# A change to a kernel

A Trainium2 kernel in raw Bass. Each change is traced through the code before it is run; then its result is given, and at the end why.

## The inputs

From the reference program:

~~~python
D_MODEL = 1024
BATCH = 1
SEQ = 256
DEPTH = 2
SC_GROUPS = 8
SC_WIDTH = 512
SC_WIDTH_CONV = 3
CF_GROUPS = 8
CF_WIDTH = 512
CF_WIDTH_CONV = 31
EV_IN = 3 * SC_WIDTH + 2 * CF_WIDTH
EV_OUT_IN = SC_WIDTH + CF_WIDTH
LRU_HEADS = 8
LRU_WIDTH = 512
LRU_BLOCK = LRU_WIDTH // LRU_HEADS
LRU_CONV = 4
LRU_C = 8.0
DIL_PATTERNS = ((128, 1), (512, 4), (2048, 16))
N_DIL_GROUPS = len(DIL_PATTERNS)
DIL_HEADS = 4
DIL_HEAD_DIM = 64
DIL_OUT = DIL_HEADS * DIL_HEAD_DIM
DIL_QKV = N_DIL_GROUPS * DIL_OUT
ATTN_BLOCK = 128
OD_IN = 2 * LRU_WIDTH + 3 * DIL_QKV
OD_OUT_IN = LRU_WIDTH + DIL_OUT
D_FF = 2816
FFN_CONV = 3
N_EVEN = (DEPTH + 1) // 2
N_ODD = DEPTH // 2
EPS = 1e-6
MIX_WIDTH = D_MODEL
POOL_WIDTH = MIX_WIDTH // 2
POOL_WINDOWS = (2, 4, 8, 16)
POOL_GROUPS = len(POOL_WINDOWS)
POOL_GC = POOL_WIDTH // POOL_GROUPS
N_HEADS = 4
QK_NOPE = 128
QK_ROPE = 64
V_HEAD = 128
QK_HEAD = QK_NOPE + QK_ROPE
MLA_WIDTH = N_HEADS * V_HEAD
Q_LORA = 384
KV_LORA = 256
Q_BLOCK = 128
def setup_inputs(seed=0):
    out = dict(first_inputs(seed))
    for name, value in second_inputs(seed + 1).items():
        if name != "x":
            out[name + "_2"] = value
    return out
def setup_inputs(seed=0):
    import zlib
    import numpy as np
    out = dict(_drawn_inputs(seed))
    spreads = {}
    factors = {'ev_cf_conv_b': 4.728,
     'ev_cf_ln_b': 8.0,
     'od_lru_conv_b': 3.863,
     'od_lru_ba': 32.679,
     'od_lru_bx': 8.0,
     'od_q_norm_g': 8.0,
     'od_k_norm_g': 8.0,
     'ffn_conv_b': 8.0,
     'ada_b_2': 6.86,
     'ffn1_norm_2': 8.0,
     'mix_norm_2': 6.043,
     'pool_scale_2': 6.293,
     'q_a_norm_2': 8.0,
     'kv_a_norm_2': 8.0,
     'ffn2_norm_2': 8.0}
    for name, (base, spread) in spreads.items():
        noise = np.random.default_rng([zlib.crc32(name.encode()), seed]).standard_normal(out[name].shape)
        drawn = base * np.exp(spread * noise) if base else spread * noise
        out[name] = __import__('jax').numpy.asarray(drawn.astype(out[name].dtype))
    for name, factor in factors.items():
        out[name] = (out[name] * factor).astype(out[name].dtype)
    return out
~~~

## The kernel

This version passes the check below. Parts that the changes do not touch are left out, as marked.

~~~python
from contextlib import ExitStack
import concourse.bass as bass
from concourse import mybir
F32 = mybir.dt.float32
F32R = mybir.dt.float32r
BF16 = mybir.dt.bfloat16
I32 = mybir.dt.int32
ALU = mybir.AluOpType
ACT = mybir.ActivationFunctionType
AX = mybir.AxisListType
P = 128
D = 1024
S = 256
KD = D // P
F = 2816
FB = 256
NFB = F // FB
EPS = 1e-6
RW = S + 2
# ... lines 20 to 62 left out
def place_params():
    cols, groups, used = {}, [[]], 0
# ... lines 65 to 73 left out
        cols[e[0]] = g * P + P - free[g]
        free[g] -= e[3]
    return cols, len(free), [P - f for f in free]
PCOL, NPG, PG_ROWS = place_params()
CONST = {}
# ... lines 79 to 85 stand in the diff
NCONST = const_layout()
def constants():
    import numpy as np
    c = np.zeros((P, NCONST), np.float32)
    def put(name, v):
        a, n = CONST[name]
        c[:v.shape[0], a:a + n] = v.reshape(v.shape[0], n)
# ... lines 93 to 115 left out
    e = np.zeros((P, 4, 16), np.float32)
    for g in range(4):
        w = 2 ** (g + 1)
        e[:, g] = (w / np.minimum(np.arange(16) + 1, w)).astype(np.float32)
# ... lines 120 to 125 stand in the diff
class Steps:
    def __init__(self, eng, sem):
        self.eng, self.sem, self.n = eng, sem, 0
    def mark(self, ins):
        ins.then_inc(self.sem, 1)
        self.n += 1
        return self.n
    def wait(self, n):
        self.eng.wait_ge(self.sem, n)
# ... lines 135 to 144 left out
U0, NUNITS = stream()
FFNS = ["ffn0", "ffn1", "fa0", "fb0", "fa1", "fb1"]
# ... lines 147 to 161 left out
NORMS = ["mix0", "ffn0", "mix1", "ffn1", "fa0", "w0", "fb0", "fa1", "w1", "fb1", "final"]
ADA_SUMS = {"ffn0": 4, "ffn1": 3, "fa0": 4, "fb0": 3, "fa1": 4}
ADA_GAP = {"od": 4, "fa0": 3, "w0": 4, "fa1": 3, "w1": 4}
AC_AT = {"ffn0": 0, "ffn1": 0, "fa0": 1536, "fb0": 0, "fa1": 1536}
ADA_FROM = dict(zip(ADA_GAP, ADA_SUMS))
ADA, ADA_AT, _a = {}, {}, 0
# ... lines 168 to 174 left out
def two_pi_parts():
    import math
    parts, rest = [], TWO_PI
    for _ in range(3):
        e = math.floor(math.log2(rest)) - 7
        part = math.floor(rest / 2.0 ** e) * 2.0 ** e
# ... lines 181 to 183 left out
def build(nc, A, const, out):
    ctx = ExitStack()
    with ctx:
        def sb(name, shape, dt=F32):
            return ctx.enter_context(nc.sbuf_tensor(name, shape, dt))
        def sem(name):
            return ctx.enter_context(nc.semaphore(name))
# ... lines 191 to 194 left out
        X = sb("X", [P, KD, S])
# ... lines 196 to 198 left out
        Z = sb("Z", [P, 6720])
        WK = sb("WK", [P, 4608])
        FX = sb("FX", [P, KD * RW], F32R)
        XH = FX[:].rearrange("p (k s) -> p k s", s=RW)
        XL = sb("XL", [P, KD, S], F32R)
        FP = [FX[:, KD * RW - 1024:], FX[:, 0:1024]]
        FH = [f[:, 0:512].rearrange("p (k s) -> p k s", s=S) for f in FP]
# ... lines 206 to 211 stand in the diff
        GM = sb("GM", [P, 6, KD])
        HG = sb("HG", [P, 4, KD])
        CA = sb("CA", [P, KD])
        SM = sb("SM", [P, 48])
# ... lines 216 to 218 left out
        RS = sb("RS", [P, 512])
# ... lines 220 to 222 left out
        PS = ctx.enter_context(nc.psum_tensor("PS", [P, 8, 512], F32))
        def bank(i, a=0, n=512, rows=slice(0, P)):
            return PS[rows, i, a:a + n]
        def banks(i, n):
            return PS[:, i:i + n, :].rearrange("p b c -> p (b c)")
        def cn(name, rows=P):
            a, n = CONST[name]
            return CN[0:rows, a:a + n]
        def pc(name, i=0, n=1):
            return PR[:, PCOL[name] + i:PCOL[name] + i + n]
        def cols(t, a, n, w=S):
            return t[:, a:a + n * w].rearrange("p (t s) -> p t s", s=w)
        def pairs(ap, w=S):
            return ap.rearrange("p (t s) -> p t s", s=w)
        def over(ap, n):
            return ap.unsqueeze(1).to_broadcast([ap.shape[0], n, ap.shape[1]])
        mask = cn("mask").rearrange("p (g k) -> p g k", g=3)
        x_in, const_in, par_in, pos_in = sem("x_in"), sem("const_in"), sem("par_in"), sem("pos_in")
        raw_in = [sem(f"raw_in{i}") for i in range(RAW)]
        hi_done = sem("hi_done")
        split_done = sem("split_done")
        w_used = sem("w_used")
        ada_in = [sem(f"ada_in{i}") for i in range(ADA_RING)]
# ... lines 246 to 251 stand in the diff
        sq_ready = sem("sq_ready")
        stat, root = sem("stat"), sem("root")
        t_ready = sem("t_ready")
        hh_ready, h_ready = sem("hh_ready"), sem("h_ready")
        hr_ready, lr_ready = sem("hr_ready"), sem("lr_ready")
        acc = sem("acc")
        g_copy, g_sum = sem("g_copy"), sem("g_sum")
        u_copy, u_sum = sem("u_copy"), sem("u_sum")
        g_first = sem("g_first")
        g_tap = sem("g_tap")
        g_act = sem("g_act")
        f_ready = sem("f_ready")
        fh_ready, fl_ready = sem("fh_ready"), sem("fl_ready")
        z_out = sem("z_out")
        o_done = sem("o_done")
        events = {}
        def ev(name):
            if name not in events:
                events[name] = sem("ev_" + name)
            return events[name]
        EV = {"U": 0, "V": 1144, "A": 2168, "B": 3192, "C": 4216, "P": 5240}
# ... lines 273 to 329 left out
        def _(sp):
# ... lines 331 to 392 left out
            for b in range(NB):
                sp.wait_ge(ev("o_sb"), 2 * (b + 1))
                sp.dma_start(out[0].rearrange("(b p) d -> b p d", p=P)[b],
                             Z[:, b * D:(b + 1) * D]).then_inc(o_done, 16)
            sp.wait_ge(o_done, 16 * NB)
        @block.gpsimd
        def _(pool):
            pool.memset(ZB[:], 0.0).then_inc(ev("zeros"), 1)
# ... lines 401 to 408 left out
            pool.dma_start(PW[:], A["pool_w_2"][0].rearrange("g c d -> c g d")).then_inc(aux_in[1], 16)
            pool.wait_ge(ev("pool_full"), 1)
            pool.dma_start(PW[:], A["pool_w_2"][1].rearrange("g c d -> c g d")).then_inc(aux_in[2], 16)
        @block.tensor
        def _(pe):
            mm = pe.matmul
# ... lines 415 to 443 stand in the diff
                order = [(k, a, b) for k in range(k_tiles) for a, b in ((0, 0), (0, 1), (1, 0))]
                if fill:
# ... lines 446 to 452 left out
            def paired(bk, lhs, k_tiles, fill=None):
                if fill:
                    for k in range(k_tiles):
                        if k % 2 == 0:
                            pe.wait_ge(hh_ready, FILL[fill] + k // 2 + 1)
                        for a in (0, 1):
                            mm(bank(bk, 0, S), lhsT=lhs(a, k), rhs=HH[:, k, :], start=k == 0 and a == 0, stop=False,
                               skip_group_check=True)
                    for k in range(k_tiles):
                        if k % 2 == 0:
                            pe.wait_ge(h_ready, FILL[fill] + k // 2 + 1)
                        last = mm(bank(bk, S, S), lhsT=lhs(0, k), rhs=HL[:, k, :], start=k == 0, stop=k == k_tiles - 1,
                                  skip_group_check=True)
                    return last
                for k in range(k_tiles):
                    mm(pairs(bank(bk)), lhsT=lhs(0, k), rhs=HP[:, k], start=k == 0, stop=False, skip_group_check=True)
                    last = mm(bank(bk, 0, S), lhsT=lhs(1, k), rhs=HH[:, k, :], start=False, stop=k == k_tiles - 1,
                              skip_group_check=True)
                return last
            def weights(n, k_tiles, off=0):
                pe.wait_ge(split_done, n + 1 + 6 * off)
# ... lines 474 to 489 stand in the diff
                    if t % 2 == 0:
                        pe.wait_ge(sq_ready, 4 * v + t // 2 + 1)
                    last = mm(bank(7, 0, S), lhsT=cn("ones"), rhs=cols(WK, 0, KD)[:, t, :],
                              start=t == 0, stop=t == KD - 1)
                last.then_inc(stat, 1)
# ... lines 495 to 505 left out
            def ffn(f, name):
                n0, fb = U0[FFNS[f]], f * NFB
                shift = name not in ("ffn0", "ffn1")
                def between():
                    norm(name)
                    for i in range(4):
                        mm(pairs(bank(i), P), lhsT=ZB[:], rhs=over(ZB[:], 4), start=True, stop=False,
                           skip_group_check=True)
# ... lines 514 to 518 left out
                def down(n, par, j, off=0, ends=False):
                    w = weights(n, 2, off)
                    pe.wait_ge(fl_ready, j + (fb + 2))
                    for m in range(KD):
                        last = product(bank(m // 2, (m % 2) * S, S), lambda p, k: w(p, k, m * P, P),
                                       lambda p, k: F[p][par][:, k, :], 2, first=False)
# ... lines 525 to 538 stand in the diff
                    for b in range(2):
                        pe.wait_ge(g_sum, 2 * i + (fb + b + 1))
# ... lines 541 to 589 left out
            for g in range(NPG):
                r = PG_ROWS[g]
                last = pe.transpose(bank(4 + g // 4, (g % 4) * P, r), WK[0:r, g * P:(g + 1) * P], cn("ident")[0:r, 0:r])
# ... lines 593 to 604 stand in the diff
                last = mm(bank(7, 0, S), lhsT=cn("ones"), rhs=cols(Z, 1144, 4)[:, t, :], start=t == 0, stop=t == 3)
            last.then_inc(ev("ln_sum"), 1)
# ... lines 607 to 613 left out
            def qk_stat(i):
                pe.wait_ge(z_out, 10 + 4 + i + 1)
                if i:
                    pe.wait_ge(ev("qk_root"), i)
                mm(bank(7), lhsT=cn("headones"), rhs=WK[:, (i % 2) * 512:(i % 2 + 1) * 512],
                   start=True, stop=True).then_inc(ev("qk_stat"), 1)
            first_units(U0["od_in"], "mix1")
            for u in range(2, 13):
# ... lines 622 to 629 stand in the diff
                        if t >= 2:
                            pe.wait_ge(ev("lru_tanh"), t - 1)
# ... lines 632 to 637 stand in the diff
            scores, turn, values = attend("dil", 0, rounds)
            pe.wait_ge(ev("qk_n"), 6)
            pe.wait_ge(z_out, 23)
# ... lines 641 to 650 left out
                project(U0["od_out"] + u, u, k_tiles=6, fill="y_od" if u == 0 else None)
            ffn(1, "ffn1")
# ... lines 653 to 660 stand in the diff
                        pe.wait_ge(ev("mq_sq"), 3 * l + 3)
                        for a, c, k in ((0, 0, 3), (3, S, 2)):
                            for t in range(k):
# ... lines 664 to 670 stand in the diff
                        pe.wait_ge(h_ready, FILL[f"cqn{l}"] + 1)
                    hq = lambda p, k: H[p][:, k, :]
# ... lines 673 to 677 left out
                pe.wait_ge(ev("pool_in"), 2 * l + 2)
                for h in range(QH):
# ... lines 680 to 685 stand in the diff
                last.then_inc(w_used, 1)
                pe.wait_ge(ev("q_out"), 3 * l + 3)
                pe.wait_ge(ada_out, ADA[f"w{l}"] + ADA_GAP[f"w{l}"])
                mm(bank(6), lhsT=cn("rot"), rhs=Z[:, ML["QR"]:ML["QR"] + 512], start=True, stop=True)
                mm(bank(0, 0, S), lhsT=cn("krdup", 64), rhs=Z[0:64, ML["KX"]:ML["KX"] + S], start=True, stop=True)
                mm(bank(0, S, S), lhsT=cn("krrot", 64), rhs=Z[0:64, ML["KX"]:ML["KX"] + S], start=True,
# ... lines 692 to 714 left out
            for b in range(NB):
                for h in range(2):
                    for t in range(4):
                        if b == 0:
                            pe.wait_ge(t_ready, 4 * NORMS.index("final") + (4 * h + t) // 2 + 1)
# ... lines 720 to 722 left out
        def _(act):
            A_ = act.activation
            act.dma_start(CN[:], const).then_inc(const_in, 16)
            for name, src, index, rows in param_rows():
# ... lines 727 to 730 left out
                dst = WK[r:r + rows, g * P:(g + 1) * P]
                if name in ("qng", "kng"):
                    for h in range(2):
                        act.dma_start(dst[:, 64 * h:64 * h + 64], v.unsqueeze(0)).then_inc(par_in, 16)
# ... lines 735 to 737 left out
                act.dma_start(dst, v.rearrange("(t p) -> t p", p=P)).then_inc(par_in, 16)
            act.dma_start(RS[:, S:2 * S].bitcast(I32), A["positions_2"].to_broadcast([P, S])).then_inc(pos_in, 16)
# ... lines 740 to 748 left out
            def raw(name, c, gain, shift=None, after=None):
                act.wait_ge(x_ready, 4 * NORMS.index(name) + c + 1)
                if after is not None and c == 2:
                    act.wait_ge(w_used, after)
                if gain is not None:
                    if shift is not None and c in (0, 2):
                        A_(XH[:, 2 * c:2 * c + 4, S:RW], SH[:, shift, 2 * c:2 * c + 4, :], ACT.Copy)
# ... lines 756 to 762 stand in the diff
                    hi(deferred)
                act.wait_ge(stat, v + 1)
                A_(RT[:, 0:S], bank(7, 0, S), ACT.Sqrt, scale=1.0 / D, bias=cn("eps")).then_inc(root, 1)
                if name == "final":
                    return
                for c in range(4):
                    act.wait_ge(t_ready, 4 * v + c + 1)
                    if shift is None:
                        A_(HH[:, 2 * c:2 * c + 2, :], T[:, 2 * c:2 * c + 2, :], ACT.Copy).then_inc(hh_ready, 1)
                    else:
                        for t in (2 * c, 2 * c + 1):
                            last = A_(HH[:, t, :], T[:, t, :], ACT.Identity, bias=MOD[:, shift + t:shift + t + 1])
                        last.then_inc(hh_ready, 1)
            def fill(chunks, ready):
                for c in range(chunks):
                    ready(c)
                    A_(HH[:, 2 * c:2 * c + 2, :], T[:, 2 * c:2 * c + 2, :], ACT.Copy).then_inc(hh_ready, 1)
# ... lines 780 to 784 left out
            def ffn(f):
                n0, fb, conv = U0[FFNS[f]], f * NFB, f < 2
                def part(j, par, ng, nu, nd, off=0):
                    C = WK[:, par * 512:(par + 1) * 512]
                    G = WK[:, 1024 + par * 512:1536 + par * 512]
                    E = WK[:, 2048 + par * 512:2560 + par * 512]
                    act.wait_ge(w_used, ng + 1 + 6 * off)
                    if not (isinstance(j, int) and j == 0):
                        act.wait_ge(f_ready, j + fb)
                    start = isinstance(j, int) and j == 0
                    if not start:
                        A_(pairs(E), PS[:, 4:6, S:], ACT.Copy).then_inc(g_copy, 1)
                    if conv:
                        act.wait_ge(g_sum, j + (fb + 1))
                        for m in range(2):
                            c = PCOL[f"fcw{f}"] + 2 * 22 + m
                            b = PCOL[f"fcb{f}"] + m
                            last = A_(C[:, m * S:(m + 1) * S], E[:, m * S:(m + 1) * S], ACT.Identity,
                                      scale=PR[:, bass.ds(2 * j + c, 1)], bias=PR[:, bass.ds(2 * j + b, 1)])
                        last.then_inc(g_first, 1)
                    hi(ng + 3, off)
                    if conv:
                        act.wait_ge(g_tap, 4 * j + (4 * fb + 4))
                    else:
                        act.wait_ge(g_sum, j + (fb + 1))
                    if start and not conv:
                        for m in range(2):
                            last = A_(C[:, m * S:(m + 1) * S], C[:, m * S:(m + 1) * S], ACT.Silu, bias=BI[:, m:m + 1])
                        last.then_inc(g_act, 1)
                    else:
                        A_(C, C, ACT.Silu).then_inc(g_act, 1)
                    act.wait_ge(w_used, nu + 1 + 6 * off)
                    if not start:
                        act.wait_ge(fl_ready, j + fb)
                        A_(pairs(G), PS[:, 6:8, S:], ACT.Copy).then_inc(u_copy, 1)
                    hi(nu + 3, off)
                    act.wait_ge(f_ready, j + (fb + 2))
                    A_(FP[par][:, 0:512], G, ACT.Copy).then_inc(fh_ready, 1)
                    if nd is not None:
                        hi(nd + 3, off)
# ... lines 825 to 914 left out
            for u in range(13):
# ... lines 916 to 919 left out
                elif u < 4:
                    if u == 2:
                        act.wait_ge(z_out, 12)
                    A_(Z[:, OD["G"] + 512 * (u - 2):][:, 0:512], b, ACT.Gelu_apprx_tanh).then_inc(z_out, 1)
# ... lines 924 to 930 stand in the diff
                    A_(WK[:, (i % 2) * 512:(i % 2 + 1) * 512], b, ACT.Square).then_inc(z_out, 1)
                else:
                    A_(cols(Z, OD["V"], 2, QKV)[:, :, 256 * (u - 10):256 * (u - 9)], pairs(b),
                       ACT.Copy).then_inc(z_out, 1)
# ... lines 935 to 941 left out
                if u == 5:
                    act.wait_ge(ev("lru_decay"), 4)
                    A_(WK[:, 2048:3072], T[:, 4:8, :].rearrange("p t s -> p (t s)"), ACT.Sqrt).then_inc(ev("lru_sqrt"), 1)
                if 5 <= u <= 10:
# ... lines 946 to 949 left out
                    A_(RT[:], bank(7), ACT.Sqrt, bias=cn("eps")).then_inc(ev("qk_root"), 1)
            rounds = dilated_rounds()
            exps, turned = softmax("dil", 0, rounds)
            def taken(r):
# ... lines 954 to 957 left out
                A_(T[:, 4 + t:4 + t + n, rd["b"] * P:(rd["b"] + 1) * P],
                   PS[:, 7, t * P:(t + n) * P].rearrange("p (t s) -> p t s", s=P), ACT.Copy).then_inc(ev("dil_taken"), 1)
# ... lines 960 to 975 left out
            norm("ffn1", deferred=U0["ffn1"] + 2)
            ffn(1)
            for l in range(2):
# ... lines 979 to 984 stand in the diff
                for c in range(4):
                    raw(f"w{l}", c, gain(1), 3 * l + 1, after=U0[f"fa{l}"] + 33)
                norm(f"w{l}", shift=m0 + 24, deferred=U0[f"w_in{l}"] + 2)
                n0 = U0[f"w_in{l}"]
                for u in range(5):
                    act.wait_ge(w_used, n0 + u + 1)
                    b = bank(u)
                    if u < 2:
# ... lines 993 to 998 left out
                        A_(WK[:, 512 * u:512 * (u + 1)], Z[:, ML["C"] + 512 * u:][:, 0:512], ACT.Square).then_inc(ev("mq_sq"), 1)
                    elif u == 2:
                        A_(Z[:, ML["C"] + 1024:][:, 0:S], b[:, 0:S], ACT.Copy).then_inc(ev("mq_out"), 1)
                        A_(WK[:, 1024:1280], b[:, 0:S], ACT.Square).then_inc(ev("mq_sq"), 1)
                        A_(Z[0:64, ML["KX"]:ML["KX"] + S], PS[0:64, 2, S:2 * S], ACT.Copy)
                    else:
                        A_(cols(Z, ML["U"], 4, 16 + S)[:, 2 * (u - 3):2 * (u - 2), 16:], pairs(b),
                           ACT.Copy).then_inc(ev("pool_in"), 1)
                    hi(n0 + u + 3)
                act.wait_ge(ev("mq_stat"), l + 1)
                A_(RT[:, 0:S], bank(7, 0, S), ACT.Sqrt, scale=1.0 / 384, bias=cn("eps"))
                A_(RT[:, S:2 * S], bank(7, S, S), ACT.Sqrt, scale=1.0 / 256, bias=cn("eps")).then_inc(ev("mq_root"), 1)
# ... lines 1011 to 1018 stand in the diff
                A_(Z[:, ML["QN"] + 512:ML["QN"] + 1024], bank(2), ACT.Copy).then_inc(ev("q_out"), 1)
                A_(Z[:, ML["QR"]:ML["QR"] + 512], bank(1), ACT.Copy).then_inc(ev("q_out"), 1)
                hi(nq + 4)
                act.wait_ge(w_used, nq + 3)
                for b in range(NB):
                    A_(Z[:, ML["V"] + 512 * b:][:, 0:512], bank(5 + 2 * b), ACT.Copy).then_inc(ev("v_out"), 1)
# ... lines 1025 to 1027 left out
                def taken(r):
                    rd = rounds[r]
                    act.wait_ge(ev("mla_o"), 2 * l + r + 1)
                    A_(T[:, 4:8, r * P:(r + 1) * P], pairs(bank(rd["o"]), P), ACT.Copy).then_inc(ev("mla_taken"), 1)
# ... lines 1032 to 1049 left out
            for b in range(NB):
                act.wait_ge(ev("out_turned"), 2 * b + 1)
                A_(Z[:, b * D:b * D + 512], bank(2 * b), ACT.Copy).then_inc(ev("o_sb"), 1)
                act.wait_ge(ev("out_turned"), 2 * b + 2)
                A_(Z[:, b * D + 512:(b + 1) * D], bank(2 * b + 1), ACT.Copy).then_inc(ev("o_sb"), 1)
        @block.vector
        def _(dve):
            own = Steps(dve, dv)
            tt, ts, stt = dve.tensor_tensor, dve.tensor_scalar, dve.scalar_tensor_tensor
            def lo(n, off=0):
                if n >= NUNITS:
                    return
                dve.wait_ge(hi_done, n + 1 + 6 * off)
                for dst, src in parts_of(n):
                    last = tt(dst(wl), src, dst(wh).bitcast(F32), ALU.subtract)
# ... lines 1065 to 1073 stand in the diff
                dve.wait_ge(x_ready, at)
# ... lines 1075 to 1084 stand in the diff
                own.link(dve.reciprocal(RS[:, 0:S], RT[:, 0:S]))
                def chunk(c):
                    dve.wait_ge(x_ready, 4 * v + c + 1)
                    for t in (2 * c, 2 * c + 1):
                        last = stt(T[:, t, :], X[:, t, :], gain(t), RS[:, 0:S], ALU.mult, ALU.mult)
                    last.then_inc(t_ready, 1)
                def rest(c):
                    dve.wait_ge(hh_ready, FILL[name] + c + 1)
                    dve.wait_ge(t_ready, 4 * v + c + 1)
                    if shift is None:
                        tt(HL[:, 2 * c:2 * c + 2, :], T[:, 2 * c:2 * c + 2, :], HH[:, 2 * c:2 * c + 2, :].bitcast(F32),
                           ALU.subtract).then_inc(h_ready, 1)
                    else:
                        for t in (2 * c, 2 * c + 1):
                            last = stt(HL[:, t, :], T[:, t, :], MOD[:, shift + t:shift + t + 1],
                                       HH[:, t, :].bitcast(F32), ALU.add, ALU.subtract)
                        last.then_inc(h_ready, 1)
                chunk(0)
                chunk(1)
                if name == "final":
                    chunk(2)
                    chunk(3)
                    return
                rest(0)
                chunk(2)
                rest(1)
                chunk(3)
                rest(2)
                rest(3)
# ... lines 1114 to 1119 left out
            def residual(i, gate):
                if gate is None:
                    x = X[:, 2 * i:2 * i + 2, :]
                    tt(x, pairs(bank(i)), x, ALU.add).then_inc(x_ready, 1)
                    return
                for t in (2 * i, 2 * i + 1):
                    last = stt(X[:, t, :], bank(i, (t % 2) * S, S), gate(t), X[:, t, :], ALU.mult, ALU.add)
                last.then_inc(x_ready, 1)
            def out_units(n0, name, gain, gate=None):
# ... lines 1129 to 1138 stand in the diff
                total, w = Z[:, bass.ds(off * D + at_z, D)], ada[:, k % ADA_RING]
                if k == 0:
                    ins = ts(total, w, CA[:, 0:1], None, ALU.mult)
                else:
                    dve.wait_ge(ada_sum, KD * off + step)
                    ins = stt(total, w, CA[:, k:k + 1], total, ALU.mult, ALU.add)
                ins.then_inc(ada_sum, 1)
            def ffn(f, name, gain, gate=None, after_first=None):
                n0, fb, conv = U0[FFNS[f]], f * NFB, f < 2
                fc = f * (NFB - 1)
                sums = ADA_SUMS.get(FFNS[f], 0)
                def part(j, par, ng, nu, nd, off=0, ks=()):
# ... lines 1151 to 1154 left out
                    C = WK[:, par * 512:(par + 1) * 512]
# ... lines 1156 to 1164 left out
                    else:
                        dve.wait_ge(g_copy, j + fc)
                        tt(pairs(E if conv else C), PS[:, 4:6, 0:S], pairs(E), ALU.add).then_inc(g_sum, 1)
                    if conv:
                        dve.wait_ge(g_first, j + (fb + 1))
                        for k in (1, 0):
                            d = 2 - k
                            for m in range(2):
# ... lines 1173 to 1175 left out
                                stt(C[:, m * S + d:(m + 1) * S], E[:, m * S:(m + 1) * S - d],
                                    PR[:, bass.ds(2 * j + w, 1)], C[:, m * S + d:(m + 1) * S],
                                    ALU.mult, ALU.add).then_inc(g_tap, 1)
# ... lines 1179 to 1186 left out
                    else:
                        dve.wait_ge(u_copy, j + fc)
                        tt(pairs(G), PS[:, 6:8, 0:S], pairs(G), ALU.add).then_inc(u_sum, 1)
# ... lines 1190 to 1196 left out
                    else:
                        tt(G, G, C, ALU.mult).then_inc(f_ready, 1)
# ... lines 1199 to 1201 left out
                    tt(FP[par][:, 512:1024], G, FP[par][:, 0:512].bitcast(F32), ALU.subtract).then_inc(fl_ready, 1)
                    if nd is not None:
                        lo(nd + 3, off)
                    ada_some(2)
                part(0, 0, n0, n0 + 1, None)
# ... lines 1207 to 1226 stand in the diff
                    rd = rounds[r]
                    n, w = len(rd["heads"]), rd["w"]
# ... lines 1229 to 1283 left out
            def gain_cols(l, i):
                m = 72 * l + 24 * i
                own.link(stt(GM[:, 3 * l + i, :], MOD[:, m + 8:m + 16], 1.0, pc(f"n{i + 1}{l}", 0, KD), ALU.add, ALU.mult))
            def half_cols(l, i):
                m = 72 * l + 48 * i
                own.link(ts(HG[:, 2 * l + i, :], MOD[:, m + 16:m + 24], 0.5, None, ALU.mult))
            def shift_cols(l, i):
                m = MOD[:, 72 * l + 24 * i:72 * l + 24 * i + 8]
                own.link(dve.tensor_copy(SH[:, 3 * l + i, :, 0], m))
                own.link(tt(SH[:, 3 * l + i, :, 1], m, SH[:, 3 * l + i, :, 0].bitcast(F32), ALU.subtract))
            n0 = U0["ev_in"]
            U = cols(Z, EV["U"], 4, 30 + S)
            V = cols(Z, EV["V"], 4)
# ... lines 1297 to 1312 left out
            own.link(tt(r2, r2, k, ALU.add))
            top = 3.1415925
            ts(r, r, top, -top, ALU.min, ALU.max).then_inc(ev("angles"), 1)
            ts(r2, r2, top, -top, ALU.min, ALU.max).then_inc(ev("angles"), 1)
# ... lines 1317 to 1323 stand in the diff
                lo(n0 + 5 + i)
                dve.wait_ge(z_out, 3 + i)
                g = WK[:, 512 * i:512 * (i + 1)]
# ... lines 1327 to 1347 left out
            for i in range(2):
                tt(SP_[:, 2 * i:2 * i + 2, 2:], pairs(bank(2 + i)), pairs(Z[:, EV["C"] + 512 * i:][:, 0:512]),
                   ALU.mult).then_inc(z_out, 1)
            dve.wait_ge(z_out, 10)
            C = cols(Z, EV["C"], 4)
# ... lines 1353 to 1361 left out
            for t in range(4):
                own.wait(marks[-4 + t])
                tt(T[:, t, :], C[:, t, :], cols(Z, EV["B"], 4)[:, t, :], ALU.mult).then_inc(ev("y_sc"), 1)
            dve.wait_ge(ev("ln_sum"), 1)
            Dv = cols(Z, EV["A"], 4)
            stt(Dv, over(bank(7, 0, S), 4), -1.0 / CF, V, ALU.mult, ALU.add).then_inc(ev("ln_diff"), 1)
# ... lines 1368 to 1375 left out
            tt(Dv, Dv, over(RS[:, 0:S], 4), ALU.mult).then_inc(ev("ln_normed"), 1)
            fill("y_ev", 4, ready)
            ffnn0, mixn1, ffnn1 = lambda t: pc("ffnn0", t), lambda t: pc("mixn1", t), lambda t: pc("ffnn1", t)
            out_units(U0["ev_out"], "ffn0", ffnn0)
# ... lines 1380 to 1386 stand in the diff
            for i, name in enumerate(("lba", "lbx")):
                own.mark(ts(SM[:, 4 * i:4 * i + 4], pc(name, 0, 4), 0.5, None, ALU.mult))
# ... lines 1389 to 1403 left out
            own.link(stt(p, p, 2.0, z, ALU.mult, ALU.add))
            ts(SM[:, 8:12], p, 2.0, None, ALU.mult).then_inc(ev("lru_cols"), 1)
# ... lines 1406 to 1412 stand in the diff
            marks = []
            for k in range(4):
# ... lines 1415 to 1429 left out
            def qk_norm(i):
# ... lines 1431 to 1433 left out
                stt(z, z, SM[:, 12:13] if i < 3 else pc("kng"), RS[:], ALU.mult, ALU.mult).then_inc(ev("qk_n"), 1)
# ... lines 1435 to 1462 left out
            dve.wait_ge(ada_out, ADA["od"] + ADA_GAP["od"])
# ... lines 1464 to 1487 left out
            norm("ffn1", ffnn1, deferred=U0["ffn1"] + 2)
            ffn(1, "fa0", lambda t: GM[:, 0, t:t + 1])
            for l in range(2):
# ... lines 1491 to 1497 stand in the diff
                    gain_cols(l, 1)
                    if l:
# ... lines 1500 to 1506 stand in the diff
                    b = 5 if u == 0 else 0
                    tt(pairs(Z[:, ML["C"] + 512 * u:][:, 0:512]), PS[:, b:b + 2, 0:S], over(RS[:, 0:S], 2), ALU.mult)
                    dve.tensor_reduce(BI[:, 2 * u:2 * u + 2], PS[:, b:b + 2, S:RW], AX.X, ALU.add).then_inc(ev("mq_raw"), 1)
# ... lines 1510 to 1518 left out
                for t in range(5):
                    c, g = (0, pc(f"qa{l}", t)) if t < 3 else (S, pc(f"kva{l}", t - 3))
                    stt(ZC[:, t, :], ZC[:, t, :], g, RS[:, c:c + S], ALU.mult, ALU.mult).then_inc(ev("mq_normed"), 1)
                lo(n0 + 7)
# ... lines 1523 to 1535 stand in the diff
                for g in range(4):
                    d = 2 ** g
                    a = 2 ** (g + 1) - 1
                    own.link(tt(dst[:, g:, a:], src[:, g:, a:], src[:, g:, a - d:16 + S - d], ALU.add))
                    src, dst, other = dst, other, dst
# ... lines 1541 to 1545 left out
                for g in range(4):
                    W = (WA, WB)[g % 2]
# ... lines 1548 to 1553 stand in the diff
                dve.wait_ge(ev("pool_diff"), 4 * l + 4)
                dve.wait_ge(ev("tables"), 2)
                own.mark(tt(pairs(t2), pairs(bank(6)), over(SIN[:], 2), ALU.mult))
# ... lines 1557 to 1560 left out
                tt(KR, KR, WK[:, 512:768], ALU.add).then_inc(ev("rope"), 1)
# ... lines 1562 to 1608 left out
~~~

## The check

Each version is built for the chip and then run in the instruction-level simulator with its race detector on. The run must end, and the outputs must be finite and agree with the reference within bounds. A version can fail by a data race, a semaphore race, a deadlock, NaN or inf, wrong values, a read of memory that it has not written, or a refusal by the build. The simulator fills memory that was never written with NaN and refuses most reads of bytes that still belong to an earlier tile. The race detector takes semaphore waits and drains, with what follows from them, as order. Queue order serves between TensorE's matmuls and transposes, except in the row-tile case below; on another engine it does not order a compute instruction's write after an earlier compute instruction's read, whatever the distance. It also counts as data races, when nothing orders them, two engines on one PSUM bank and 32-partition quadrant, reads included; two matmuls from different row tiles of one tiling mode into one bank and quadrant; and two Pool instructions in which different Q7 cores both read or both write the same 16 partitions, the cores being counted from each operand's start partition. A wait on an engine's compute instruction covers its earlier compute instructions. Most reads of SBUF or PSUM bytes last written under another tensor's name are refused, padding included.

## Change 1, to the kernel above

~~~diff
--- before.py
+++ after.py
@@ -79,7 +79,7 @@
 def const_layout():
     at = 0
     for name, n in (("ident", P), ("mask", 3 * 2 * P), ("ones", P), ("headones", P), ("rot", P), ("cmask", 2 * P),
-                    ("krdup", P), ("krrot", P), ("edge", 4 * 16), ("freq", 1), ("eps", 1), ("one", 1)):
+                    ("krdup", P), ("krrot", P), ("pick", 7), ("edge", 4 * 16), ("freq", 1), ("eps", 1), ("one", 1)):
         CONST[name] = (at, n)
         at += n
     return at
@@ -120,6 +120,9 @@
     put("edge", e)
     inv = (np.float32(1.0) / np.power(np.float32(10000.0), np.arange(0, 64, 2, dtype=np.float32) / np.float32(64))).astype(np.float32)
     put("freq", np.tile(inv, 4)[:, None])
+    pk = np.zeros((P, 7), np.float32)
+    pk[:, 3] = 1.0
+    put("pick", pk)
     put("eps", np.full((P, 1), EPS, np.float32))
     put("one", np.ones((P, 1), np.float32))
     return c
@@ -206,6 +209,7 @@
         FL = [f[:, 512:1024].rearrange("p (k s) -> p k s", s=S) for f in FP]
         SH = sb("SH", [P, 6, KD, 2], F32R)
         BI = sb("BI", [P, 4])
+        AR = sb("AR", [P, D])
         PR = sb("PR", [P, NPG * P])
         MOD = sb("MOD", [P, N_ADA * KD])
         CN = sb("CN", [P, NCONST])
@@ -246,6 +250,7 @@
         ada_sum = sem("ada_sum")
         ada_used = sem("ada_used")
         ada_out = sem("ada_out")
+        ada_rows, ada_taken = sem("ada_rows"), sem("ada_taken")
         aux_in = [sem(f"aux_in{i}") for i in range(3)]
         dv, av = sem("dv"), sem("av")
         x_ready = sem("x_ready")
@@ -415,29 +420,24 @@
             H, F = (HH, HL), (FH, FL)
             def raw_unit(n, dst, shift, first=None, between=None):
                 w = weights(n, KD)
-                cols_n = RW if shift else S
+                width = RW if shift else S
+                v = 4 * NORMS.index(first) if first else 0
                 for m in range(2):
-                    b, c = dst(m)
-                    if first and m == 0:
-                        v = 4 * NORMS.index(first)
-                        for k in range(KD):
-                            if k % 2 == 0:
-                                pe.wait_ge(hr_ready, v + k // 2 + 1)
-                            for a in (0, 1):
-                                mm(bank(b, c, cols_n), lhsT=w(a, k, m * P, P), rhs=XH[:, k, 0:cols_n],
-                                   start=k == 0 and a == 0, stop=False, skip_group_check=True)
-                        for k in range(KD):
-                            if k % 2 == 0:
-                                pe.wait_ge(lr_ready, v + k // 2 + 1)
-                            last = mm(bank(b, c, S), lhsT=w(0, k, m * P, P), rhs=XL[:, k, :], start=False,
-                                      stop=k == KD - 1, skip_group_check=True)
-                        between()
-                        continue
+                    if m and first in ADA_GAP and first[0] == "f":
+                        pe.wait_ge(ada_taken, list(ADA_GAP).index(first) + 1)
                     for k in range(KD):
+                        if first and m == 0 and k % 2 == 0:
+                            pe.wait_ge(hr_ready, v + k // 2 + 1)
                         for a in (0, 1):
-                            mm(bank(b, c, cols_n), lhsT=w(a, k, m * P, P), rhs=XH[:, k, 0:cols_n],
+                            mm(bank(dst + m, 0, width), lhsT=w(a, k, m * P, P), rhs=XH[:, k, 0:width],
                                start=k == 0 and a == 0, stop=False, skip_group_check=True)
-                        last = mm(bank(b, c, S), lhsT=w(0, k, m * P, P), rhs=XL[:, k, :], start=False,
+                if first:
+                    between()
+                for m in range(2):
+                    for k in range(KD):
+                        if first and m == 0 and k % 2 == 0:
+                            pe.wait_ge(lr_ready, v + k // 2 + 1)
+                        last = mm(bank(dst + m, 0, S), lhsT=w(0, k, m * P, P), rhs=XL[:, k, :], start=False,
                                   stop=k == KD - 1, skip_group_check=True)
                 last.then_inc(w_used, 1)
             def product(dst, lhs, rhs, k_tiles, first=True, fill=None):
@@ -474,16 +474,21 @@
                 v = [w[:, n % SPL, 0:UNIT_SIZE.get(n, UNIT)].rearrange("p (k n) -> p k n", k=k_tiles)
                      for w in (wh, wl)]
                 return lambda part, k, a, m: v[part][:, k, a:a + m]
-            def ada_units(name, vectors, bk=6):
+            def ada_sum_rows(name, bk):
+                n, at = ADA_GAP[name], AC_AT[ADA_FROM[name]]
                 if ADA[name]:
                     pe.wait_ge(ada_out, ADA[name])
-                pe.wait_ge(ada_sum, KD * (ADA[name] + ADA_GAP[name]))
-                at = AC_AT[ADA_FROM[name]]
-                for a in vectors:
-                    for t in range(KD):
-                        last = mm(bank(bk, KD * a + t, 1), lhsT=Z[:, at + a * D + t * P:at + a * D + (t + 1) * P],
-                                  rhs=cn("ones")[:, 0:1], start=True, stop=True)
-                    last.then_inc(ada_used, 1)
+                pe.wait_ge(ada_sum, KD * (ADA[name] + n))
+                for h in range(2):
+                    for v in range(n):
+                        last = mm(bank(bk + h, 0, 512, slice(0, 4)), lhsT=cn("pick")[:, 3 - v:7 - v],
+                                  rhs=Z[:, at + v * D + 512 * h:at + v * D + 512 * h + 512], start=v == 0, stop=v == n - 1)
+                last.then_inc(ada_rows, 1)
+            def ada_turn(name, bk):
+                pe.wait_ge(ada_taken, list(ADA_GAP).index(name) + 1)
+                for t in range(KD):
+                    last = pe.transpose(bank(bk, 4 * t, 4), AR[0:4, t * P:(t + 1) * P], cn("ident")[0:4, 0:4])
+                last.then_inc(ada_used, 1)
             def norm(name):
                 v = NORMS.index(name)
                 for t in range(KD):
@@ -525,14 +530,16 @@
                         if ends and m in (1, 3, 5):
                             last.then_inc(acc, 1)
                     last.then_inc(w_used, 1)
-                raw_unit(n0, lambda m: (4 + m, 0), shift, first=name, between=between)
+                if name in ADA_GAP:
+                    ada_sum_rows(name, 5)
+                raw_unit(n0, 4, shift, first=name, between=between)
                 if name == "ffn1":
                     pe.wait_ge(ada_out, ADA["od"] + ADA_GAP["od"])
                 pe.wait_ge(root, NORMS.index(name) + 1)
-                raw_unit(n0 + 1, lambda m: (6 + m, 0), shift)
+                raw_unit(n0 + 1, 6, shift)
                 if name in ADA_GAP:
                     pe.wait_ge(g_sum, fb + 1)
-                    ada_units(name, range(ADA_GAP[name]), 5)
+                    ada_turn(name, 5)
                     pe.wait_ge(ada_out, ADA[name] + ADA_GAP[name])
                 pe.wait_ge(h_ready, FILL[name] + 4)
                 with pe.Fori(0, 5) as i:
@@ -593,12 +600,12 @@
             last.then_inc(ev("par_turned"), 1)
             pe.wait_ge(ev("zeros"), 1)
             def first_units(n0, name):
-                raw_unit(n0, lambda m: (0, m * S), False, first=name, between=lambda: norm(name))
-                raw_unit(n0 + 1, lambda m: (1, m * S), False)
+                raw_unit(n0, 0, False, first=name, between=lambda: norm(name))
+                raw_unit(n0 + 1, 4, False)
             first_units(U0["ev_in"], "mix0")
             for u in range(2, 10):
-                if u >= 6:
-                    pe.wait_ge(z_out, u - 5)
+                if u >= 4:
+                    pe.wait_ge(z_out, max(u - 5, 2))
                 project(U0["ev_in"] + u, u % 6, fill="mix0" if u == 2 else None)
             pe.wait_ge(ev("cf_conv"), 4)
             for t in range(4):
@@ -622,8 +629,9 @@
                 if u >= 4:
                     pe.wait_ge(z_out, 10 + u - 3)
                 project(U0["od_in"] + u, u % 4, fill="mix1" if u == 2 else None, token=u >= 10)
+                if u == 3:
+                    ada_sum_rows("od", 6)
                 if u in (3, 4):
-                    ada_units("od", (2 * u - 6, 2 * u - 5))
                     pe.wait_ge(aux_in[0], 16 * 16)
                     for t in (2 * u - 6, 2 * u - 5):
                         pe.wait_ge(ev("lru_xc"), t + 1)
@@ -632,6 +640,8 @@
                         mm(bank(4 + t % 2, 0, S), lhsT=PW[:, t, :], rhs=T[:, t, :], start=True, stop=True)
                         mm(bank(4 + t % 2, S, S), lhsT=PX[:, t, :], rhs=T[:, t, :], start=True,
                            stop=True).then_inc(ev("lru_gates"), 1)
+                if u == 5:
+                    ada_turn("od", 6)
                 if 5 <= u <= 10:
                     qk_stat(u - 5)
             rounds = dilated_rounds()
@@ -653,8 +663,8 @@
             for l in range(2):
                 ffn(2 + 2 * l, f"fa{l}")
                 n0 = U0[f"w_in{l}"]
-                raw_unit(n0, lambda m: (5 + m, 0), True, first=f"w{l}", between=lambda: norm(f"w{l}"))
-                raw_unit(n0 + 1, lambda m: (m, 0), True)
+                raw_unit(n0, 5, True, first=f"w{l}", between=lambda: norm(f"w{l}"))
+                raw_unit(n0 + 1, 0, True)
                 for u in range(2, 5):
                     project(n0 + u, u, fill=f"w{l}" if u == 2 else None, narrow=64 if u == 2 else P)
                     if u == 3:
@@ -664,7 +674,7 @@
                                 last = mm(bank(7, c, S), lhsT=cn("ones"), rhs=cols(WK, 0, 5)[:, a + t, :],
                                           start=t == 0, stop=t == k - 1)
                         last.then_inc(ev("mq_stat"), 1)
-                ada_units(f"w{l}", range(ADA_GAP[f"w{l}"]))
+                ada_sum_rows(f"w{l}", 5)
                 for i in range(2):
                     w = weights(U0[f"q_b{l}"] + i, 3)
                     if i == 0:
@@ -680,6 +690,7 @@
                     last = product(bank(3 + h // 2, (h % 2) * S, S), lambda p, k: w(p, k, 256 * h, P),
                                    lambda p, k: H[p][:, 3 + k, :], 2)
                 last.then_inc(ev("kn_full"), 1)
+                ada_turn(f"w{l}", 6)
                 for b in range(NB):
                     last = product(bank(5 + 2 * b), lambda p, k: H[p][:, 3 + k, b * P:(b + 1) * P],
                                    lambda p, k: w(p, k, 0, 1024).rearrange("p (h c) -> p h c", c=256)[:, :, 128:256], 2)
@@ -756,7 +767,11 @@
                     for t in (2 * c, 2 * c + 1):
                         last = A_(XH[:, t, 0:S], X[:, t, :], ACT.Copy, scale=gain(t))
                     last.then_inc(hr_ready, 1)
-                A_(cols(WK, 0, KD)[:, 2 * c:2 * c + 2, :], X[:, 2 * c:2 * c + 2, :], ACT.Square).then_inc(sq_ready, 1)
+                for i in {0: (0,), 1: (1,), 2: (), 3: (2, 3)}[c]:
+                    A_(cols(WK, 0, KD)[:, 2 * i:2 * i + 2, :], X[:, 2 * i:2 * i + 2, :], ACT.Square).then_inc(sq_ready, 1)
+            def ada_take(name, bk):
+                act.wait_ge(ada_rows, list(ADA_GAP).index(name) + 1)
+                A_(AR[0:4, :].rearrange("p (h c) -> p h c", h=2), PS[0:4, bk:bk + 2, :], ACT.Copy).then_inc(ada_taken, 1)
             def norm(name, shift=None, deferred=None):
                 v = NORMS.index(name)
                 if deferred is not None:
@@ -924,7 +939,7 @@
                 elif u < 10:
                     i = u - 4
                     if i == 0:
-                        act.wait_ge(ada_used, ADA["od"] + ADA_GAP["od"])
+                        ada_take("od", 6)
                     A_(Z[:, OD["Q"] + 512 * i:][:, 0:512], b, ACT.Copy).then_inc(ev("qk_out"), 1)
                     if i >= 2:
                         act.wait_ge(ev("qk_stat"), i - 1)
@@ -979,6 +994,8 @@
                 m0 = 72 * l
                 gain = lambda i: lambda t: GM[:, 3 * l + i, t:t + 1]
                 for c in range(4):
+                    if c == 2:
+                        ada_take(f"fa{l}", 5)
                     raw(f"fa{l}", c, gain(0), 3 * l, after=U0[("ffn1", "fb0")[l]] + 33)
                 norm(f"fa{l}", shift=m0, deferred=U0[f"fa{l}"] + 2)
                 ffn(2 + 2 * l)
@@ -1011,8 +1028,8 @@
                 act.wait_ge(ev("mq_normed"), 5 * l + 5)
                 A_(HH[:, 0:5, :], pairs(Z[:, 0:1280]), ACT.Copy).then_inc(hh_ready, 1)
                 nq = U0[f"q_b{l}"]
+                ada_take(f"w{l}", 5)
                 act.wait_ge(w_used, nq + 1)
-                act.wait_ge(ada_used, ADA[f"w{l}"] + ADA_GAP[f"w{l}"])
                 A_(Z[:, ML["QN"]:ML["QN"] + 512], bank(0), ACT.Copy).then_inc(ev("q_out"), 1)
                 hi(nq + 3)
                 act.wait_ge(w_used, nq + 2)
@@ -1065,9 +1082,9 @@
                 last.then_inc(split_done, 1)
             def ada_read(name, bk=6):
                 at, n = ADA[name], ADA_GAP[name]
-                dve.wait_ge(ada_used, n + at)
-                m = MOD[:, KD * at:KD * (at + n)]
-                tt(m, bank(bk, 0, KD * n), m, ALU.add).then_inc(ada_out, n)
+                dve.wait_ge(ada_used, list(ADA_GAP).index(name) + 1)
+                m = MOD[:, KD * at:KD * (at + n)].rearrange("p (v t) -> p v t", t=KD)
+                tt(m, bank(bk, 0, 4 * KD).rearrange("p (t v) -> p v t", v=4)[:, 0:n, :], m, ALU.add).then_inc(ada_out, n)
             def raw_lo(name, c, gain):
                 at = 4 * NORMS.index(name) + c + 1
                 dve.wait_ge(hr_ready, at)
@@ -1075,10 +1092,12 @@
                 for t in (2 * c, 2 * c + 1):
                     last = stt(XL[:, t, :], X[:, t, :], gain(t), XH[:, t, 0:S].bitcast(F32), ALU.mult, ALU.subtract)
                 last.then_inc(lr_ready, 1)
-            def norm(name, gain, shift=None, deferred=None):
+            def norm(name, gain, shift=None, deferred=None, before=None):
                 v = NORMS.index(name)
                 if name != "final":
                     raw_lo(name, 3, gain)
+                if before is not None:
+                    lo(before)
                 if deferred is not None:
                     lo(deferred)
                 dve.wait_ge(root, v + 1)
@@ -1129,10 +1148,12 @@
                 for u in range(4):
                     dve.wait_ge(w_used, n0 + u + 1)
                     residual(u, gate)
-                    if u:
+                    if 0 < u < 3:
                         raw_lo(name, u - 1, gain)
                     if u < 3:
                         lo(n0 + u + 3)
+                    if u == 2:
+                        raw_lo(name, 2, gain)
             def ada_step(at, at_z, off, k):
                 step = KD * at + k
                 dve.wait_ge(ada_in[k % ADA_RING], 16 * (step // ADA_RING + 1) + 16 * (KD // ADA_RING) * off)
@@ -1207,20 +1228,21 @@
                 if after_first is not None:
                     after_first()
                 steps = [((4 * b,), (4 * b + 1,), (4 * b + 2, 4 * b + 3)) if sums else () for b in range(2)]
-                n = sums or (4 if f == len(FFNS) - 1 else 5)
+                n = sums or 4
                 with dve.Fori(0, n) as i:
                     for b in range(2):
                         part(2 * i + (1 + b), 1 - b, n0 + 2 + 3 * b, n0 + 3 + 3 * b, n0 + 4 + 3 * b, i, steps[b])
                 for j in range(2 * n + 1, NFB):
-                    part(j, j % 2, n0 - 1 + 3 * j, n0 + 3 * j, n0 + 1 + 3 * j)
+                    part(j, j % 2, n0 - 1 + 3 * j, n0 + 3 * j, n0 + 1 + 3 * j if j + 1 < NFB else None)
                 for i in range(4):
                     if i < 3:
                         dve.wait_ge(acc, 3 * f + i + 1)
                     else:
                         dve.wait_ge(w_used, n0 + 33)
                     residual(i, gate)
-                    if i and name != "final":
-                        raw_lo(name, i - 1, gain)
+                    if name != "final":
+                        for c in {0: (), 1: (0,), 2: (), 3: (1, 2)}[i]:
+                            raw_lo(name, c, gain)
             def attention(st, l, rounds):
                 R = len(rounds)
                 def masked(r):
@@ -1317,7 +1339,7 @@
             lo(n0 + 3)
             for u in range(2):
                 dve.wait_ge(w_used, n0 + u + 1)
-                tt(pairs(Z[:, EV["A"] + 512 * u:][:, 0:512]), pairs(bank(u)), over(RS[:, 0:S], 2), ALU.mult).then_inc(z_out, 1)
+                tt(pairs(Z[:, EV["A"] + 512 * u:][:, 0:512]), PS[:, 4 * u:4 * u + 2, 0:S], over(RS[:, 0:S], 2), ALU.mult).then_inc(z_out, 1)
                 if u == 0:
                     lo(n0 + 4)
             for i in range(2):
@@ -1380,7 +1402,7 @@
             norm("ffn0", ffnn0, deferred=U0["ffn0"] + 2)
             dve.wait_ge(ev("silu_c"), 1)
             ffn(0, "mix1", mixn1)
-            norm("mix1", mixn1, deferred=U0["od_in"] + 2)
+            norm("mix1", mixn1, deferred=U0["od_in"] + 2, before=U0["od_in"] + 1)
             n0 = U0["od_in"]
             XP = cols(Z, OD["X"], 4, 3 + S)
             own.mark(dve.memset(XP[:, :, 0:3], 0.0))
@@ -1406,7 +1428,7 @@
             lo(n0 + 3)
             for u in range(2):
                 dve.wait_ge(w_used, n0 + u + 1)
-                tt(XP[:, 2 * u:2 * u + 2, 3:], pairs(bank(u)), over(RS[:, 0:S], 2), ALU.mult).then_inc(z_out, 1)
+                tt(XP[:, 2 * u:2 * u + 2, 3:], PS[:, 4 * u:4 * u + 2, 0:S], over(RS[:, 0:S], 2), ALU.mult).then_inc(z_out, 1)
             lo(n0 + 4)
             dve.wait_ge(z_out, 12)
             own.wait(own.n)
@@ -1491,7 +1513,7 @@
                 m0 = 72 * l
                 gain = lambda i: lambda t: GM[:, 3 * l + i, t:t + 1]
                 half = lambda i: lambda t: HG[:, 2 * l + i, t:t + 1]
-                norm(f"fa{l}", gain(0), shift=m0, deferred=U0[f"fa{l}"] + 2)
+                norm(f"fa{l}", gain(0), shift=m0, deferred=U0[f"fa{l}"] + 2, before=U0[f"fa{l}"] + 1)
                 def after_first():
                     ada_read(f"fa{l}", 5)
                     dve.wait_ge(ada_out, ADA[f"fa{l}"] + ADA_GAP[f"fa{l}"])
@@ -1500,7 +1522,7 @@
                         half_cols(1, 0)
                     shift_cols(l, 2 - l)
                 ffn(2 + 2 * l, f"w{l}", gain(1), half(0), after_first)
-                norm(f"w{l}", gain(1), shift=m0 + 24, deferred=U0[f"w_in{l}"] + 2)
+                norm(f"w{l}", gain(1), shift=m0 + 24, deferred=U0[f"w_in{l}"] + 2, before=U0[f"w_in{l}"] + 1)
                 n0 = U0[f"w_in{l}"]
                 for u in range(2):
                     dve.wait_ge(w_used, n0 + u + 1)
@@ -1523,13 +1545,6 @@
                 dve.wait_ge(hh_ready, FILL[f"cqn{l}"] + 1)
                 dve.wait_ge(ev("mq_normed"), 5 * l + 5)
                 tt(HL[:, 0:5, :], pairs(Z[:, 0:1280]), HH[:, 0:5, :].bitcast(F32), ALU.subtract).then_inc(h_ready, 1)
-                ada_read(f"w{l}")
-                dve.wait_ge(ada_out, ADA[f"w{l}"] + ADA_GAP[f"w{l}"])
-                gain_cols(l, 2)
-                half_cols(l, 1)
-                shift_cols(1, 0 if l == 0 else 2)
-                if l == 0:
-                    gain_cols(1, 0)
                 dve.wait_ge(ev("pool_in"), 2 * l + 2)
                 WA, WB = cols(WK, 0, 4, 16 + S), cols(WK, 1088, 4, 16 + S)
                 src, dst, other = UP, WA, WB
@@ -1548,6 +1563,13 @@
                     stt(cols(WK, 2176, 4)[:, g, :], W[:, g, 16:], 1.0 / 2 ** (g + 1), UP[:, g, 16:],
                         ALU.mult, ALU.subtract).then_inc(ev("pool_diff"), 1)
                 lo(n0 + 9)
+                ada_read(f"w{l}")
+                dve.wait_ge(ada_out, ADA[f"w{l}"] + ADA_GAP[f"w{l}"])
+                gain_cols(l, 2)
+                half_cols(l, 1)
+                shift_cols(1, 0 if l == 0 else 2)
+                if l == 0:
+                    gain_cols(1, 0)
                 QR, t2 = Z[:, ML["QR"]:ML["QR"] + 512], WK[:, 0:512]
                 KR = Z[:, ML["KR"]:ML["KR"] + S]
                 dve.wait_ge(ev("rot_full"), l + 1)
~~~

### Trace

1. Hunks in order.
- `CONST` gains "pick" (7 columns), `constants` fills column 3 with ones.
- `AR` [P, 1024] fp32; semaphores `ada_rows`, `ada_taken`.
- `raw_unit`: one bank per m, all `XH` products first, then `between()`, then the `XL` products.
- `ada_units` becomes `ada_sum_rows` (banks bk, bk+1, rows 0:4) and `ada_turn` (8 transposes, bank bk, 32 columns).
- PE `ffn`, `first_units` (banks 0,1 and 4,5), od and w call sites.
- ACT: squares of chunks 2 and 3 both at c=3; `ada_take` at od, fa, w.
- DVE: `ada_read` view, `before` in `norm`, moved `raw_lo`, a skipped last `lo`, new bank views, `ada_read("w")` moved.

2. Arithmetic of the new sums. `lhsT=cn("pick")[:, 3 - v:7 - v]`: v=0 takes 3:7, one in local column 0; v=1 takes 2:6, column 1; v=3 takes 0:4, column 3. Row v therefore receives vector v's column sum, and other rows add zero. With n=3, row 3 is zero but written. The two halves fill 512 fp32 each, exactly one bank. `AR[0:4]` is laid out (h c), so column t*128+p is right. The transpose puts it at bank column 4t+v, partition p; `rearrange("p (t v) -> p v t", v=4)[:, 0:n, :]` matches MOD's (v t). Values agree with the removed code.

3. Legality. Lhs and rhs are fp32, K=128, M=4, N=512; the ACT read is PS[0:4, bk:bk+2], and ACT may read PSUM. The transpose has K=4 with a 4x4 identity, fp32 into PSUM. PE reads only rows 0:4 of `AR`, all written by ACT. `AR` costs 4096 bytes a partition, `CN` 28. The full space total cannot be formed from the printed lines.

4. Counts. `ADA_GAP` order is od, fa0, w0, fa1, w1, so the targets are 1..5. PE raises `ada_rows` once per name in that order, ACT raises `ada_taken` once, `ada_turn` raises `ada_used` once, and `ada_read` waits index+1. Could an old `ada_used` wait with larger counts remain? The two printed ACT ones are removed; left-out lines do not show.

5. od by hand. `ada_sum_rows("od", 6)` after u=3 uses banks 6 and 7. Bank 7 last held mix1's statistic, read by ACT's Sqrt. Project u=2 with fill waited on `hh_ready`, which ACT raises after that Sqrt, so the overwrite is ordered. ACT at u=4 takes banks 6:8. At u=5 `ada_turn` waits `ada_taken` >= 1 before the transposes, and `qk_stat(0)` on bank 7 follows on PE. No reader meets a writer there.
ACT's removed `ada_used` wait protected Z's sums before it writes `OD["Q"]`. `ada_take` waits `ada_rows`, raised on the last PE instruction reading Z, so the protection stands.
Cycle? ACT's u=4 needs PE's u=3 sums; PE's u=5 needs ACT's u=4. These point backwards. DVE's `ada_read("od")` is in left-out lines; its place relative to `lo(n0 + 5)` and the lru steps is not visible.

6. fa by hand. At `ffn` entry, PE writes rows in banks 5 and 6. The previous FFN's last readers of banks 4..7 precede `f_ready`, then `fl_ready`, which `down` waited on. `raw_unit(n0, 4, ...)`: m=0 fills bank 4 as `hr_ready` goes from v+1 to v+4; m=1 enters bank 5 after `ada_taken`. ACT takes at c=2, before producing hr 3 and 4, and needs only `ada_rows`, issued before the raw unit. So no circle. Unit n0+1 uses banks 6,7 later. `ada_turn` writes bank 5 after `g_sum`, DVE reads it in `after_first`, and PE waits `ada_out` before the loop. New sums at Z 1536 overlap the old 0..3071, but DVE issues them after `ada_read`, which follows PE's reads through `ada_used`.

7. w by hand. Banks 5,6 (raw) are read by DVE with `mq_raw`. PE waited `mq_sq` >= 3l+3 at u=3; ACT squares Z columns that DVE wrote, though the intervening ACT wait is left out. The sums follow u=4. `ada_take` precedes ACT's QN write, replacing the removed wait. `ada_turn(…, 6)` waits `ada_taken`, so both bank 6 and the following V product in bank 5 are safe. `mm(bank(6), lhsT=cn("rot"))` still waits `ada_out`. DVE reaches `ada_read` after pool and `lo(n0 + 9)`; ACT's `hi(nq + 4)` is unit n0+9 and waits `w_used` nq+2, which is earlier than anything waiting on `ada_out`. The loop does not close.

8. `between()` now runs before lr. Its zero matmuls overwrite banks 0..3; do the residual reads precede? `hr_ready` v+4 follows `x_ready` chunk 3, raised by DVE's last residual. Ordered. `norm` needs sq 4, which ACT gives at c=3 (2,3), four increments in total. Square chunk 2 in WK comes after the `after` wait of c=2.

9. Bank moves. ev_in: units 0,1 use banks 0,1 and 4,5; DVE reads `PS[:, 4u:4u+2, 0:S]`. Projects: u=4 bank 4 and u=5 bank 5 wait z_out 2; u=6 bank 0 waits 2; u=7 bank 1 waits 2; u=8 bank 2 waits 3. All correct. The parameter transposes used bank 4 upwards; the copy into PR feeds the mix0 gain ahead of `hr_ready`; its exact lines are left out. od: projects u=4,5 wait z_out 11, 12 on banks 0,1. Gates in banks 4,5 wait `lru_xc`, and DVE waits z_out 12 before the convolution, after its bank 4,5 read.

10. `lo` accounting. For j=10, nd is n0+31, so the skipped call was `lo(n0+34)`, the next stage's unit 1. mix1, fa and w all pass `before` = U0+1, then `deferred` = U0+2, keeping `split_done` in order; final has none left. PE's unit 1 waits for root, and ACT still does hi of that unit in its last part. `n = sums or 4` changes nothing, since only fb1 has no sums and it already had 4.

11. `raw_lo` moves. In `out_units`, u=1 does 0, u=2 does 1, `lo(n0+5)`, then 2; it needs hr chunk 2, hence x_ready chunk 2, already raised. An ACT `w_used` condition can be met, as DVE has already waited `w_used` n0+3 at u=2. In `ffn`, i=1 does 0, i=3 does 1 and 2, `norm` does 3. Each chunk once, in order, on disjoint X chunks.

12. Weighing: no printed fault survives. The riskiest access is the row sums in banks 5,6 beside the raw unit, closed by the `ada_taken` wait at m=1. Remaining doubt is the unseen od `ada_read` position and the space total. The forecast is a pass.

Verdict before the run: it passes the check (chance of passing: 80 in 100).

### Result

The version passed the check. It also gave the right result on a Trainium2 chip.

## Why change 1 passed

A near version failed with a data race:

~~~text
PsumBankConflict: PSUM bank conflict (core 0): PE WRITE(PS) and the earlier Activation READ(PS) both use PSUM bank 5, partitions 0-31, and nothing orders them: the earlier instruction is Activation instruction #555 and engine PE is only synchronized with Activation instructions through #554.
Prior Instruction I-7575 : ACT Activation wait:S[ada_rows]>=3 out=[dt.float32@AR_set:[[1024, 4], [1, 1024]]] in=[dt.float32@PS_set+2560:[[4096, 4], [1, 1024]], 0, 1, 0] func=ActivationFunctionType.Copy  update:S[ada_taken]++1
[cut]
~~~

From that version to this one:

~~~diff
--- before.py
+++ after.py
@@ -691,9 +691,9 @@
                                    lambda p, k: H[p][:, 3 + k, :], 2)
                 last.then_inc(ev("kn_full"), 1)
+                ada_turn(f"w{l}", 6)
                 for b in range(NB):
                     last = product(bank(5 + 2 * b), lambda p, k: H[p][:, 3 + k, b * P:(b + 1) * P],
                                    lambda p, k: w(p, k, 0, 1024).rearrange("p (h c) -> p h c", c=256)[:, :, 128:256], 2)
                 last.then_inc(w_used, 1)
-                ada_turn(f"w{l}", 6)
                 pe.wait_ge(ev("q_out"), 3 * l + 3)
                 pe.wait_ge(ada_out, ADA[f"w{l}"] + ADA_GAP[f"w{l}"])
~~~

The tightest place is the w stage. `ada_sum_rows(f"w{l}", 5)` leaves rows in banks 5 and 6. ACT's `ada_take(f"w{l}", 5)` reads both through `PS[0:4, bk:bk + 2, :]`. PE then writes bank 5 again with the V product `bank(5 + 2 * b)` at b=0. The read uses partitions 0-3, inside the first 32-partition quadrant that the product also writes.

`ada_turn(f"w{l}", 6)` keeps these apart: it begins with a wait on `ada_taken` (3 for w0), and it now stands before the V products on PE's queue.

In the near version it stood after them. The message names the ACT read waiting `ada_rows` >= 3 and updating `ada_taken`, against a PE write to bank 5. The PE instruction is not named; likely it is the V product at b=0. PE was synchronized only through ACT instruction #554, likely the `HH[:, 0:5, :]` copy printed just before `ada_take`. The `q_out` wait, which would cover the read, comes only after the V products. `pool_in` is raised before it.

The message states the deciding rule: two engines on one bank and quadrant need an order. The Trainium skill's PSUM page says the same of the chip, where a collision raises an error. The present version also ran correctly on a chip; the near version there is not run.

The trace in hindsight. The forecast was right. Step 7 decided it: it named the V product in bank 5 and the `ada_taken` wait in `ada_turn` ahead of it. Step 12 ranked the fa stage's `m` = 1 wait as riskiest, while the near run failed in the w stage.

Step 10 is false in "PE's unit 1 waits for root": `first_units` for mix1 and the w stage call `raw_unit(n0 + 1, ...)` with no root wait between; only `ffn` has one. No cycle follows, since ACT's root needs `stat`, which PE raises in `between()`, before unit 1.

The pass settles for the check the space total of step 3 and the unseen place of od's `ada_read` in step 5. Steps 4, 5, 7 and 9 admitted left-out lines.

To carry over. When a PSUM result gains a reader on another engine, find the next matmul that reuses each bank read, and check that the wait on the reader stands before that matmul on the TensorE queue, not after it.
